# A seventh extra weight slot for the layer-0 expert stream: placement, turn length and landing counts

A Trainium2 kernel in raw Bass, reviewed for correctness before it was run.

## The reference

~~~python
import math
import jax, jax.numpy as jnp
from jax import lax
import numpy as np
D_MODEL = 1024
BATCH = 1
SEQ = 512
DEPTH = 2
CTX_LEN = 256
GRID_W = 64
HEAD_DIM = 64
N_HEADS_A = (D_MODEL // 2) // HEAD_DIM
N_KV_A = N_HEADS_A // 4
GQA_GROUP = N_HEADS_A // N_KV_A
WINDOW = 128
BLOCK = 128
BAND = BLOCK + 2 * WINDOW
CONV_CH = D_MODEL // 4
CONV_W = 3
DIFF_DIM = 32
N_HEADS_C = (D_MODEL // 4) // (2 * DIFF_DIM)
N_EXPERTS = 16
EXPERT_FF = D_MODEL
CAPACITY_FACTOR = 2
ROPE_THETA = 10000.0
EPS = 1e-6
NEG_INF = -1e30
A_Q = N_HEADS_A * HEAD_DIM
A_KV = N_KV_A * HEAD_DIM
C_QK = N_HEADS_C * 2 * DIFF_DIM
C_V = N_HEADS_C * 2 * DIFF_DIM
PROJ_SPLITS = (A_Q, A_KV, A_KV, CONV_CH, CONV_CH, CONV_CH, C_QK, C_QK, C_V)
PROJ_DIM = A_Q + 2 * A_KV + 3 * CONV_CH + 2 * C_QK + C_V
MIX_DIM = A_Q + CONV_CH + C_V
kernel_name = 'hybrid_parallel_heads_ec_moe_dit'
def _rmsnorm(x, g):
    xf = x.astype(jnp.float32)
    y = xf * lax.rsqrt(jnp.mean(xf * xf, axis=-1, keepdims=True) + EPS)
    return (y * g.astype(jnp.float32)).astype(x.dtype)
def _split_proj(p):
    outs, start = [], 0
    for w in PROJ_SPLITS:
        outs.append(p[..., start:start + w])
        start += w
    return outs
def _axial_angles(L, n):
    rows = L // GRID_W
    row = jnp.broadcast_to(jnp.arange(rows, dtype=jnp.float32)[:, None], (rows, GRID_W)).reshape(-1)
    col = jnp.broadcast_to(jnp.arange(GRID_W, dtype=jnp.float32)[None, :], (rows, GRID_W)).reshape(-1)
    inv = ROPE_THETA ** (-jnp.arange(0, n, 2, dtype=jnp.float32) / n)
    return row[:, None] * inv[None, :], col[:, None] * inv[None, :]
def _rotate(x, ang):
    shape = (1, ang.shape[0]) + (1,) * (x.ndim - 3) + (ang.shape[1],)
    cos = jnp.cos(ang).reshape(shape).astype(x.dtype)
    sin = jnp.sin(ang).reshape(shape).astype(x.dtype)
    x1, x2 = jnp.split(x, 2, axis=-1)
    return jnp.concatenate([x1 * cos - x2 * sin, x2 * cos + x1 * sin], axis=-1)
def _rope_2d(x):
    L, d = x.shape[1], x.shape[-1]
    ang_r, ang_c = _axial_angles(L, d // 2)
    xr, xc = jnp.split(x, 2, axis=-1)
    return jnp.concatenate([_rotate(xr, ang_r), _rotate(xc, ang_c)], axis=-1)
def _window_gqa(q, k, v, kc, vc, sink):
    B, L, H, dh = q.shape
    Lc = kc.shape[1]
    nblk = L // BLOCK
    qb = jnp.moveaxis((q * dh ** -0.5).reshape(B, nblk, BLOCK, N_KV_A, GQA_GROUP, dh), 1, 0)
    pad = ((0, 0), (WINDOW, WINDOW), (0, 0), (0, 0))
    kp = jnp.pad(k, pad)
    vp = jnp.pad(v, pad)
    sink_l = jnp.broadcast_to(sink.astype(jnp.float32).reshape(1, N_KV_A, GQA_GROUP, 1, 1),
                              (B, N_KV_A, GQA_GROUP, BLOCK, 1))
    def block(args):
        qi, i = args
        start = i * BLOCK
        kb = lax.dynamic_slice_in_dim(kp, start, BAND, axis=1)
        vb = lax.dynamic_slice_in_dim(vp, start, BAND, axis=1)
        qpos = start + jnp.arange(BLOCK)
        kpos = start - WINDOW + jnp.arange(BAND)
        ok = (jnp.abs(qpos[:, None] - kpos[None, :]) <= WINDOW) & (kpos >= 0)[None, :] & (kpos < L)[None, :]
        s_loc = jnp.einsum('bqkgd,bskd->bkgqs', qi, kb).astype(jnp.float32)
        s_loc = jnp.where(ok, s_loc, NEG_INF)
        s_ctx = jnp.einsum('bqkgd,bckd->bkgqc', qi, kc).astype(jnp.float32)
        p = jax.nn.softmax(jnp.concatenate([s_ctx, s_loc, sink_l], axis=-1), axis=-1).astype(v.dtype)
        return (jnp.einsum('bkgqc,bckd->bqkgd', p[..., :Lc], vc)
                + jnp.einsum('bkgqs,bskd->bqkgd', p[..., Lc:Lc + BAND], vb))
    out = lax.map(block, (qb, jnp.arange(nblk)))
    return jnp.moveaxis(out, 0, 1).reshape(B, L, H * dh)
def _ctx_gqa(qc, kc, vc, sink):
    B, Lc, H, dh = qc.shape
    qg = (qc * dh ** -0.5).reshape(B, Lc, N_KV_A, GQA_GROUP, dh)
    s = jnp.einsum('bqkgd,bckd->bkgqc', qg, kc).astype(jnp.float32)
    sink_l = jnp.broadcast_to(sink.astype(jnp.float32).reshape(1, N_KV_A, GQA_GROUP, 1, 1),
                              (B, N_KV_A, GQA_GROUP, Lc, 1))
    p = jax.nn.softmax(jnp.concatenate([s, sink_l], axis=-1), axis=-1)[..., :Lc].astype(vc.dtype)
    return jnp.einsum('bkgqc,bckd->bqkgd', p, vc).reshape(B, Lc, H * dh)
def _short_conv(h, gb, gc, w):
    L = h.shape[1]
    half = CONV_W // 2
    up = jnp.pad(gc * h, ((0, 0), (half, half), (0, 0)))
    y = sum(up[:, j:j + L] * w[j] for j in range(CONV_W))
    return gb * y
def _diff_weights(qi, K, lam):
    d = qi.shape[-1]
    s = jnp.einsum('bqhjd,bkhjd->bhjqk', qi * d ** -0.5, K).astype(jnp.float32)
    p = jax.nn.softmax(s, axis=-1)
    return p[:, :, 0] - lam * p[:, :, 1]
def _diff_attn_latent(q, k, v, kc, vc, lam):
    B, L, H, _, d = q.shape
    K = jnp.concatenate([kc, k], axis=1)
    V = jnp.concatenate([vc, v], axis=1)
    qb = jnp.moveaxis(q.reshape(B, L // BLOCK, BLOCK, H, 2, d), 1, 0)
    def block(qi):
        a = _diff_weights(qi, K, lam).astype(V.dtype)
        return jnp.einsum('bhqk,bkhe->bqhe', a, V)
    out = lax.map(block, qb)
    return jnp.moveaxis(out, 0, 1).reshape(B, L, H, 2 * d)
def _diff_attn_ctx(qc, kc, vc, lam):
    a = _diff_weights(qc, kc, lam).astype(vc.dtype)
    return jnp.einsum('bhqk,bkhe->bqhe', a, vc)
def _mixer(hx, hc, w_in, w_out, sink, conv_w, lam_p, subln, lam_init, need_ctx):
    B, L, _ = hx.shape
    Lc = hc.shape[1]
    qa, ka, va, cin, cb, cc, qd, kd, vd = _split_proj(hx @ w_in)
    qa_c, ka_c, va_c, cin_c, cb_c, cc_c, qd_c, kd_c, vd_c = _split_proj(hc @ w_in)
    ka_c = ka_c.reshape(B, Lc, N_KV_A, HEAD_DIM)
    va_c = va_c.reshape(B, Lc, N_KV_A, HEAD_DIM)
    ya = _window_gqa(_rope_2d(qa.reshape(B, L, N_HEADS_A, HEAD_DIM)),
                     _rope_2d(ka.reshape(B, L, N_KV_A, HEAD_DIM)),
                     va.reshape(B, L, N_KV_A, HEAD_DIM), ka_c, va_c, sink)
    yb = _short_conv(cin, cb, cc, conv_w)
    lp = lam_p.astype(jnp.float32)
    lam = jnp.exp(jnp.sum(lp[0] * lp[1])) - jnp.exp(jnp.sum(lp[2] * lp[3])) + lam_init
    kd_c = kd_c.reshape(B, Lc, N_HEADS_C, 2, DIFF_DIM)
    vd_c = vd_c.reshape(B, Lc, N_HEADS_C, 2 * DIFF_DIM)
    yd = _diff_attn_latent(_rope_2d(qd.reshape(B, L, N_HEADS_C, 2, DIFF_DIM)),
                           _rope_2d(kd.reshape(B, L, N_HEADS_C, 2, DIFF_DIM)),
                           vd.reshape(B, L, N_HEADS_C, 2 * DIFF_DIM), kd_c, vd_c, lam)
    yd = (_rmsnorm(yd, subln) * (1.0 - lam_init)).reshape(B, L, C_V)
    out_x = jnp.concatenate([ya, yb, yd], axis=-1) @ w_out
    if not need_ctx:
        return out_x, None
    yac = _ctx_gqa(qa_c.reshape(B, Lc, N_HEADS_A, HEAD_DIM), ka_c, va_c, sink)
    ybc = _short_conv(cin_c, cb_c, cc_c, conv_w)
    ydc = _diff_attn_ctx(qd_c.reshape(B, Lc, N_HEADS_C, 2, DIFF_DIM), kd_c, vd_c, lam)
    ydc = (_rmsnorm(ydc, subln) * (1.0 - lam_init)).reshape(B, Lc, C_V)
    out_c = jnp.concatenate([yac, ybc, ydc], axis=-1) @ w_out
    return out_x, out_c
def _ec_moe(h, router, w_gate, w_up, w_down):
    B, n, _ = h.shape
    cap = CAPACITY_FACTOR * n // N_EXPERTS
    aff = jax.nn.softmax((h @ router).astype(jnp.float32), axis=-1)
    g, idx = lax.top_k(jnp.swapaxes(aff, 1, 2), cap)
    bidx = jnp.arange(B)[:, None, None]
    xs = h[bidx, idx]
    a = jnp.einsum('becd,edf->becf', xs, w_gate)
    u = jnp.einsum('becd,edf->becf', xs, w_up)
    y = jnp.einsum('becf,efd->becd', jax.nn.silu(a) * u, w_down) * g[..., None].astype(h.dtype)
    return jnp.zeros_like(h).at[bidx, idx].add(y)
def setup_inputs(seed: int = 0) -> dict:
    key = jax.random.key(seed)
    ks = jax.random.split(key, 20)
    D = D_MODEL
    f32 = jnp.float32
    def nrm(k, shape, s):
        return jax.random.normal(k, shape, f32) * s
    return {
        'x': nrm(ks[0], (BATCH, SEQ, D), 1.0),
        'c': nrm(ks[1], (BATCH, D), 1.0),
        'ctx': nrm(ks[2], (BATCH, CTX_LEN, D), 1.0),
        'c_ctx': nrm(ks[3], (D,), 1.0),
        'w_ada': nrm(ks[4], (DEPTH, D, 6 * D), 0.5 * D ** -0.5),
        'b_ada': nrm(ks[5], (DEPTH, 6 * D), 0.02),
        'norm1': 1.0 + nrm(ks[6], (DEPTH, D), 0.02),
        'norm2': 1.0 + nrm(ks[7], (DEPTH, D), 0.02),
        'w_in': nrm(ks[8], (DEPTH, D, PROJ_DIM), D ** -0.5),
        'w_out': nrm(ks[9], (DEPTH, MIX_DIM, D), MIX_DIM ** -0.5),
        'attn_sink': nrm(ks[10], (DEPTH, N_HEADS_A), 0.5),
        'conv_w': nrm(ks[11], (DEPTH, CONV_W, CONV_CH), CONV_W ** -0.5),
        'diff_lambda': nrm(ks[12], (DEPTH, 4, DIFF_DIM), 0.1),
        'diff_subln': 1.0 + nrm(ks[13], (DEPTH, 2 * DIFF_DIM), 0.02),
        'router': nrm(ks[14], (DEPTH, D, N_EXPERTS), D ** -0.5),
        'w_gate': nrm(ks[15], (DEPTH, N_EXPERTS, D, EXPERT_FF), D ** -0.5),
        'w_up': nrm(ks[16], (DEPTH, N_EXPERTS, D, EXPERT_FF), D ** -0.5),
        'w_down': nrm(ks[17], (DEPTH, N_EXPERTS, EXPERT_FF, D), EXPERT_FF ** -0.5),
        'norm_final': 1.0 + nrm(ks[18], (D,), 0.02),
    }
def reference(x, c, ctx, c_ctx, w_ada, b_ada, norm1, norm2, w_in, w_out, attn_sink, conv_w,
              diff_lambda, diff_subln, router, w_gate, w_up, w_down, norm_final):
    silu_c = jax.nn.silu(c)
    silu_cc = jax.nn.silu(c_ctx)
    for l in range(DEPTH):
        need_ctx = l < DEPTH - 1
        mod_x = silu_c @ w_ada[l] + b_ada[l]
        mod_c = silu_cc @ w_ada[l] + b_ada[l]
        sh1, sc1, g1, sh2, sc2, g2 = jnp.split(mod_x[:, None, :], 6, axis=-1)
        csh1, csc1, cg1, csh2, csc2, cg2 = jnp.split(mod_c, 6, axis=-1)
        lam_init = 0.8 - 0.6 * math.exp(-0.3 * l)
        hx = _rmsnorm(x, norm1[l]) * (1.0 + sc1) + sh1
        hc = _rmsnorm(ctx, norm1[l]) * (1.0 + csc1) + csh1
        ox, oc = _mixer(hx, hc, w_in[l], w_out[l], attn_sink[l], conv_w[l], diff_lambda[l],
                        diff_subln[l], lam_init, need_ctx)
        x = x + g1 * ox
        hx2 = _rmsnorm(x, norm2[l]) * (1.0 + sc2) + sh2
        x = x + g2 * _ec_moe(hx2, router[l], w_gate[l], w_up[l], w_down[l])
        if need_ctx:
            ctx = ctx + cg1 * oc
            hc2 = _rmsnorm(ctx, norm2[l]) * (1.0 + csc2) + csh2
            ctx = ctx + cg2 * _ec_moe(hc2, router[l], w_gate[l], w_up[l], w_down[l])
    return _rmsnorm(x, norm_final)
_drawn_inputs = setup_inputs
def setup_inputs(seed=0):
    import zlib
    import numpy as np
    out = dict(_drawn_inputs(seed))
    spreads = {}
    factors = {'norm1': 5.367,
     'norm2': 6.235,
     'attn_sink': 8.0,
     'diff_subln': 190.915,
     'norm_final': 23.819,
     'diff_lambda': 2.739}
    for name, (base, spread) in spreads.items():
        noise = np.random.default_rng([zlib.crc32(name.encode()), seed]).standard_normal(out[name].shape)
        drawn = base * np.exp(spread * noise) if base else spread * noise
        out[name] = __import__('jax').numpy.asarray(drawn.astype(out[name].dtype))
    for name, factor in factors.items():
        out[name] = (out[name] * factor).astype(out[name].dtype)
    return out
~~~

## The kernel before

This version passed the check below.

Parts that the change does not touch are left out, as marked.

~~~python
import math
from contextlib import ExitStack
import numpy as np
import concourse.bass as bass
from concourse import mybir
F32 = mybir.dt.float32
F32R = mybir.dt.float32r
BF16 = mybir.dt.bfloat16
U32 = mybir.dt.uint32
ALU = mybir.AluOpType
ACT = mybir.ActivationFunctionType
AX_X = mybir.AxisListType.X
AX_XY = mybir.AxisListType.XY
P = 128
GRID_W = 64
ROPE_THETA = 10000.0
EPS = 1e-6
MASKED = -1e30
RING = 12
SLOT = 2048
HEAD = 64
DIFF = 32
CAPACITY_FACTOR = 2
CONV_W = 3
SMALL = 174
LAMBDAS = 256
def rope_tables(seq):
    pos = np.arange(seq)
    parts = []
    for dim in (HEAD, DIFF):
        half = dim // 2
        inv = (np.float32(ROPE_THETA) ** (-np.arange(0, half, 2, dtype=np.float32) / np.float32(half))).astype(np.float32)
        cos, sin = [], []
        for axis in ((pos // GRID_W).astype(np.float32), (pos % GRID_W).astype(np.float32)):
            ang = (axis[:, None] * inv[None, :]).astype(np.float32)
            c, s = np.cos(ang).astype(np.float32), np.sin(ang).astype(np.float32)
            cos += [c, c]
            sin += [-s, s]
        parts += [np.concatenate(cos, 1), np.concatenate(sin, 1)]
    tab = np.concatenate(parts, 1)
    return np.ascontiguousarray(tab.reshape(seq // P, P, -1).transpose(1, 0, 2))
def by_partition(w, rows, cols=None):
    k, n = w.shape[-2:]
    cols = cols or n
    lead = w.shape[:-2]
    w = w.reshape(*lead, k // (rows * P), rows, P, n // cols, cols)
    w = np.moveaxis(w, -2, -5) if cols < n else w[..., 0, :]
    return np.ascontiguousarray(np.swapaxes(w, -3, -2))
def small_columns(c, c_ctx, norm1, norm2, conv_w, diff_subln, b_ada, attn_sink, diff_lambda):
    rows = [a.reshape(-1, P) for a in (c, c_ctx, norm1, norm2, conv_w, np.tile(diff_subln, (1, 2)), b_ada)]
    flat = [np.broadcast_to(a.reshape(1, -1), (P, a.size)) for a in (attn_sink, diff_lambda)]
    return np.ascontiguousarray(np.concatenate([a.T for a in rows] + flat, 1))
def build_program(nc, x, ctx, w_ada, w_adat, w_ahead, c_rows, w_in, w_out, router, w_gate, w_up, w_down, norm_final, small_in, rope, numbers, out):
    DEPTH, D = w_adat.shape[0], x.shape[2]
    PROJ = 256 * w_in.shape[1]
    GROUPS = 12
    HEAD_GROUPS = w_ada.shape[1]
    SEQ, CTX = x.shape[1], ctx.shape[1]
    NX, NC = SEQ // P, CTX // P
    NB = NX + NC
    T = NB * P
    KD = D // P
    NE = router.shape[3]
    F = w_gate.shape[5]
    KF = F // P
    CAPX, CAPC = CAPACITY_FACTOR * SEQ // NE, CAPACITY_FACTOR * CTX // NE
    CAP = CAPX + CAPC
    HW = D // (2 * HEAD)
    NKV = HW // 4
    PAIRS = HW // 2
    HD = D // (8 * DIFF)
    NG = 2 * HD
    assert (D, F, KD, NX, NC, NE, HW, HD, PROJ) == (1024, 1024, 8, 4, 2, 16, 8, 4, 2304)
    assert (CAPX, CAPC) == (64, 32)
    UNITS_E = 12
    es = ExitStack()
    def sb(name, shape, dt=F32):
        return es.enter_context(nc.sbuf_tensor(name, shape, dt))
    def sem(name):
        return es.enter_context(nc.semaphore(name))
    res = nc.dram_tensor("residual", (T, D), F32, kind="Internal").ap()
    xnd = nc.dram_tensor("normed_rows", (T, D), F32, kind="Internal").ap()
    silu_row = nc.dram_tensor("silu_rows", (2, D), F32, kind="Internal").ap()
    ring = sb("ring", [P, RING, SLOT])
    arena_at = nc.sbuf_base
    arena = sb("arena", [P, 25360 + SLOT])
    BIG = 7680
    def area(off, *dims):
        n = int(np.prod(dims))
        ap = arena[:, off:off + n]
        if len(dims) == 2:
            ap = ap.rearrange("p (a b) -> p a b", a=dims[0])
        return ap
    hT = area(0, 8, T)
    convo = area(6144, 2, T)
    products = area(6144, 3 * D // 2).bitcast(BF16).rearrange("p (a k) -> p a k", a=3)
    qT = area(BIG, 4, T)
    kTd = area(BIG + 3072, 2, T)
    v_sb = area(BIG + 4608, NB, P)
    qd = [area(BIG + 5376, 2, T), ring[:, 9, 0:2 * T].rearrange("p (c m) -> p c m", c=2)]
    vd_sb = area(BIG + 6912, NB, 256)
    kd = area(BIG + 8448, 4, T // 2)
    KEY_HALVES = [(0, 1, 4), (2, 3, 5)]
    NPROB = 6
    prob = [area(BIG + 9984 + 769 * n, 769) for n in range(NPROB)]
    PT = [area(BIG + 14598, 6, P), area(BIG + 15366, 6, P)]
    PT += [ring[:, 11, 768 * n:768 * n + 768].rearrange("p (a m) -> p a m", a=6) for n in range(2)]
    dout = ring[:, 10, 0:2 * T].rearrange("p (c m) -> p c m", c=2)
    WK = BIG + 14592
    ropet = area(WK, NX, 192)
    rtmp = area(WK + 768, 512)
    rq = [area(WK + 1280 + 512 * n, 512) for n in range(2)]
    kraw = area(WK + 2304, P)
    rk = [area(WK + 2432 + 2 * P * n, 2 * P) for n in range(2)]
    kprod = area(WK + 2944, P)
    PADX, PADC = SEQ + 2, CTX + 2
    upad = area(BIG + 16134, 2, PADX + PADC)
    n_x = [area(BIG + at, D) for at in (7424, 8448, 10240)]
    n_n = [area(BIG + 11264 + D * n, D) for n in range(2)]
    n_j = area(BIG + 5376, D)
    AHEAD = 2
    ahead = area(BIG + 9472, AHEAD * P)
    ahead_no = area(BIG + 9728, AHEAD * P)
    o_x = [area(BIG + D * n, D) for n in range(3)]
    o_n = [area(BIG + 3072 + D * n, D) for n in range(2)]
    o_h = [area(BIG + 5120 + D * n, 8, P) for n in range(2)]
    g1row = [area(BIG + 7168, D), area(BIG + 8192, D)]
    o_t = area(BIG + 9216, D)
    held = [area(8192 + D * t, D) for t in range(NX)]
    h_n = [area(BIG + 9216 - D * n, D) for n in range(2)]
    MOE1 = BIG + 5120
    onehot = area(BIG + 4608, NX * P)
    last_onehot = area(MOE1 + 1536, NX * P)
    last_yg = area(MOE1 + 512, 512)
    END_BANKS = [(6, 7), (5, 4), (0, 1), (3, 2)]
    xg = [area(BIG + 10240, D), area(MOE1 + 1536, D)]
    sg = [area(BIG + 12032, F), area(MOE1 + 2560, 512)]
    hrow = [area(BIG + 13056, F), sg[1]]
    yg = [area(BIG + 14080, D), area(MOE1 + 3072, 512)]
    work = [area(BIG + 16384, 2 * P), area(MOE1 + 2560, 2 * P)]
    g2row = [area(BIG + 16640, D), area(MOE1 + 3840, 512)]
    AHEAD_SLOTS = 2
    ahead_w = [area(BIG + 10240 + SLOT * n, 2, D) for n in range(AHEAD_SLOTS)]
    ahead_c = area(BIG + 14336, 2, D)
    ahead_p = [area(at, D).bitcast(BF16).rearrange("p (a k) -> p a k", a=2) for at in (BIG + 16640, BIG + 7424)]
    sqd = area(BIG + 8448, 2, T)
    xs = [[area(BIG + 5120 + 8 * CAP * n, 8, CAP) for n in range(2)], [area(MOE1 + 8 * CAPX * n, 8, CAPX) for n in range(2)]]
    hTs = [area(BIG + 5120 + 16 * CAP, 6, P), area(MOE1 + 16 * CAPX, 4, P)]
    LATE = [SLOT * n for n in range(6)]
    EXTRA = [LATE, [BIG + 11536 + SLOT * n for n in range(4)] + LATE[0:4] + [BIG + 9488]]
    EARLY = [0, 4]
    UNDER_HT = 3
    assert UNDER_HT * SLOT == 8 * T
    assert DEPTH == 2
    ident = sb("ident", [P, P])
    identb = sb("identb", [P, P], BF16)
    masks = sb("masks", [P, 2, P], BF16)
    halves = sb("halves", [P, 2])
    LISTS = 80
    sel = sb("sel", [P, NE])
    eps = sb("eps", [P, 1])
    small = sb("small", [P, SMALL])
    pack = small[:, 0:62]
    bcol = small[:, 62:158].rearrange("p (l k) -> p l k", l=DEPTH)
    sinkb = small[:, 158:SMALL]
    sinkp = sinkb.bitcast(BF16)
    sink_rest = arena[:, LAMBDAS:LAMBDAS + 16]
    sink_piece = arena[:, LAMBDAS + 16:LAMBDAS + 24].bitcast(BF16)
    cs = sb("cs", [P, KD, 32])
    modrow = sb("modrow", [P, 512])
    lgpart = [modrow[:, P * n:P * n + P] for n in range(2)]
    modsum = sb("modsum", [P, 4, 2])
    mod = sb("mod", [P, DEPTH, 48, 2])
    acol = sb("acol", [P, DEPTH, 2, KD, 2])
    base_row = cs[:, 0, :].rearrange("p (s e) -> p s e", s=2)
    sel_ctx = cs[:, 1, 0:NE]
    shift_prod = cs[:, 2:6, :].rearrange("p a b -> p (a b)").rearrange("p (k e) -> p k e", k=KD)
    shift_part = cs[:, 6, :]
    lamr = arena[:, 0:LAMBDAS]
    lamp = sb("lamp", [P, DEPTH, 2, DIFF])
    lam2 = sb("lam2", [P, DEPTH, 2])
    nlam = sb("nlam", [P, DEPTH])
    sublc = sb("sublc", [P, DEPTH])
    stat = sb("stat", [P, 3, NB])
    smx = sb("smx", [P, 3, 8])
    rout = sb("rout", [P, DEPTH, KD, 2 * NE])
    aff = sb("aff", [P, NB, NE])
    affm = sb("affm", [P, 2, NB])
    afft = sb("afft", [P, 2, 96])
    vals = sb("vals", [LISTS, CAPX])
    idx = sb("idx", [LISTS, CAPX], U32)
    vpad = sb("vpad", [LISTS, P])
    ipad = sb("ipad", [LISTS, P])
    high = sb("high", [P, 2 * NE])
    first = sb("first", [P, NE])
    apart = sb("apart", [P, NE])
    token = sb("token", [P, NE])
    spread = sb("spread", [P, 4])
    gT = sb("gT", [P, 2, NE])
    iT = sb("iT", [CAP, NE], U32)
    jT = sb("jT", [P, 2, NE], U32)
    gcur = sb("gcur", [P, 2])
    gidx = sb("gidx", [CAP, 1], U32)
    cidx = sb("cidx", [CAPC, 1], U32)
    sidx = sb("sidx", [P, 2], U32)
    rootx = sb("rootx", [P, 1])
    perch = sb("perch", [1, 5, 2])
    psum = es.enter_context(nc.psum_tensor("psum", [P, 4096], F32))
    def bank(b, n=512, off=0):
        return psum[:, b * 512 + off:b * 512 + off + n]
    units = []
    where = {}
    def plan(key, srcs):
        where[key] = len(units)
        units.extend(srcs)
    def ada_units(l, g):
        return [(w_ada[l, g, h], 4) for h in range(2)]
    def win_units(l):
        order = [0, 1, 2, 6, 7, 8, 3, 5, 4]
        return [(w_in[l, j], 8) for j in order]
    def wout_units(l):
        return [(w_out[l, h], 2) for h in range(4)]
    LONG_UNITS, LONG_SLOTS = w_adat.shape[1], 5
    AHEAD_UNITS = w_ahead.shape[1]
    assert 4 * HEAD_GROUPS == 2 * AHEAD_UNITS == 4 * NX
    LONG_CHUNK = 4 * HEAD_GROUPS
    LONG_CHUNKS = 2 * LONG_UNITS
    assert LONG_CHUNK + LONG_CHUNKS == 4 * GROUPS
    for g in range(HEAD_GROUPS):
        plan(("ada", 0, g), ada_units(0, g))
    for l in range(DEPTH):
        win_all = win_units(l)
        plan(("winA", l), win_all[0:3])
        plan(("winD", l), win_all[3:6])
        for tile in range(3):
            plan(("winC", l, tile), win_all[6 + tile:7 + tile])
        plan(("wout", l), wout_units(l))
        turn = RING + len(EXTRA[l])
        plan(("exp", l), [None for m in range(UNITS_E * NE) if m % turn < RING])
    ahead_sum = sem("ahead_sum")
    ahead_landed = [sem(f"ahead_landed{s}") for s in range(AHEAD_SLOTS)]
    s_ahead_c = sem("ahead_c_rows")
    long_sum = sem("long_sum")
    long_landed = [sem(f"long_landed{s}") for s in range(LONG_SLOTS)]
    s_crow = sem("c_rows_loaded")
    s_crs = sem("c_rows_silu")
    s_crd = sem("silu_row_stored")
    free = sem("ring_free")
    landed = [sem(f"ring_landed{s}") for s in range(RING)]
    extra_landed = [sem(f"extra_landed{s}") for s in range(EARLY[1] + len(LATE))]
    TURN = [RING + len(x) for x in EXTRA]
    FIRST_IN_RING = 8
    def place_in_turn(l, u):
        if l == 0 or not FIRST_IN_RING <= u < RING + EARLY[l]:
            return u
        u -= FIRST_IN_RING
        return RING + u if u < EARLY[l] else FIRST_IN_RING + u - EARLY[l]
    def long_place(l, m):
        turn, u = divmod(m, TURN[l])
        u = place_in_turn(l, u)
        if u < RING:
            n = where[("exp", l)] + u
            return ring[:, n % RING, :], landed[n % RING], 16 * (n // RING + 1 + turn)
        x = u - RING
        at = EXTRA[l][x]
        if l == 0:
            return arena[:, at:at + SLOT], extra_landed[EARLY[1] + x], 16 * (turn + 1)
        loads = len(range(RING + x - EARLY[1], UNITS_E * NE, TURN[0])) if x >= EARLY[1] else 0
        return arena[:, at:at + SLOT], extra_landed[x], 16 * (turn + 1 + loads)
    spare = [long_place(DEPTH - 1, UNITS_E * (NE - 2) + 9 + n)[0][:, 0:D] for n in range(2)]
    FGAIN_UNIT = UNITS_E * (NE - 2) + 8
    fgain = long_place(DEPTH - 1, FGAIN_UNIT)[0][:, 0:D]
    def spent(n):
        beside = UNITS_E * NE - len(range(where[("exp", 0)], where[("winA", 1)]))
        return n + beside * (n >= where[("winA", 1)])
    def slot(n, k):
        return ring[:, n % RING, :].rearrange("p (k m) -> p k m", k=k)
    def long_slot(l, j):
        return ring[:, (where[("winC", l, 0)] + j) % RING, :].rearrange("p (a k) -> p a k", a=2)
    def c_row(l, s):
        return long_slot(l, LONG_SLOTS)[:, s, :]
    def long_streams(l):
        return 2 if l < DEPTH - 1 else 1
    def long_loaded(l, u):
        before = sum(len(range(u % LONG_SLOTS, LONG_UNITS, LONG_SLOTS)) for j in range(l))
        return long_landed[u % LONG_SLOTS], 16 * (before + u // LONG_SLOTS + 1)
    def long_summed(l, units):
        return long_sum, sum(LONG_CHUNKS * long_streams(j) for j in range(l)) + 2 * units * long_streams(l)
    LONG_A = [(0, 0, 4, 4, 5, 8, 8, 8), (0, 2, 2, 3, 3, 3, 4, 4)]
    LONG_D = [(7, 5, 5, 5, 5, 0, 0), (3, 3, 3, 2, 0, 0, 0)]
    for l in range(DEPTH):
        assert sum(LONG_A[l]) + sum(LONG_D[l]) == LONG_CHUNKS * long_streams(l)
    def arrive(e, n):
        e.wait_ge(landed[n % RING], 16 * (n // RING + 1))
    s_const = sem("const_made")
    s_cload = sem("const_loaded")
    s_lamr = sem("lambdas_then_router_loaded")
    s_cs = sem("silu_ready")
    s_row = sem("ada_row")
    s_adaT = sem("ada_transposed")
    s_col = sem("ada_col")
    s_lamx = sem("lambda_sums")
    dch = sem("dve_chain")
    ach = sem("act_chain")
    pch = sem("pool_chain")
    s_norm = [sem("norm_scales1"), sem("norm_scales2")]
    s_lam = sem("lambda_ready")
    s_nf = sem("final_gain_loaded")
    s_num = sem("first_then_all_numbers_loaded")
    f_sum = sem("final_summed")
    last_lat = sem("last_latents_down")
    lat_yg = sem("last_latents_gated")
    ahead_mm = sem("ahead_rows_summed")
    ahead_x = sem("ahead_rows_complete")
    first_in = [sem(f"first_in{j}") for j in range(3)]
    first_tab = sem("first_rope_table")
    lead_in = [sem(f"lead_in{j}") for j in range(3)]
    f_rms = sem("final_rms")
    f_out = sem("final_scaled")
    s_end = sem("out_stored")
    chains = {"d": 0, "a": 0, "p": 0}
    def dlink(e, ins):
        chains["d"] += 1
        ins.then_inc(dch, 1)
        e.wait_ge(dch, chains["d"])
    def alink(e, ins):
        chains["a"] += 1
        ins.then_inc(ach, 1)
        e.wait_ge(ach, chains["a"])
    def plink(e, ins):
        chains["p"] += 1
        ins.then_inc(pch, 1)
        e.wait_ge(pch, chains["p"])
    def nq(l):
        return NB if l < DEPTH - 1 else NX
    class Step:
        pass
    def attention(l):
        steps = []
        for kind in "DW":
            for b in range(nq(l)):
                for n in range(HD):
                    st = Step()
                    st.kind, st.b, st.n, st.i = kind, b, n, len(steps)
                    if b >= NX:
                        st.blocks = list(range(NX, NB))
                    elif kind == "D":
                        st.blocks = [j for half in KEY_HALVES for j in half]
                    else:
                        st.blocks = list(range(NX, NB)) + [j for j in (b - 1, b, b + 1) if 0 <= j < NX]
                    st.keys = P * len(st.blocks)
                    st.width = st.keys + (kind == "W")
                    st.pair = b * 2 + n // 2 if kind == "D" else 2 * nq(l) + b * 4 + n
                    st.closes = kind == "W" or n % 2 == 1
                    st.pt = [st.i % 4] if kind == "D" else [2 * (st.i % 2), 2 * (st.i % 2) + 1]
                    steps.append(st)
        return steps
    def narrow(st):
        return st.kind == "W" and len(st.blocks) == NC
    def scores_at(st, x):
        return 1024 * x + (512 * (st.i % 2) if narrow(st) else 0)
    def half_keys(st):
        return st.keys // 2
    def scored(st, x):
        s0 = scores_at(st, x)
        if st.kind == "W":
            return psum[:, s0:s0 + st.width]
        return psum[:, s0:s0 + 1024].rearrange("p (h k) -> p h k", h=2)[:, :, 0:half_keys(st)]
    def key_place(t):
        h = int(t in KEY_HALVES[1])
        return h, P * KEY_HALVES[h].index(t)
    def turned_at(st, x):
        return 2048 + x * st.keys
    def values_at(st):
        return 3584
    SQUARES_AT, SQUARE_CHUNKS = 1, 4
    def square_columns(l, c):
        n = nq(l) * P // 2
        return c % 2, slice(c // 2 * n, c // 2 * n + n), n
    def square_chunk(l, st):
        c = st.i - 4 * nq(l) - SQUARES_AT
        return square_columns(l, c) if st.kind == "W" and 0 <= c < SQUARE_CHUNKS else None
    SHIFT_MADE, SHIFT_SPREAD = 2, 3
    def shift_columns(l):
        return NE if l == DEPTH - 1 else 2 * NE
    ATT = [attention(l) for l in range(DEPTH)]
    def conv_plan(l):
        if l == DEPTH - 1:
            cuts = [(0, 3, 6, 8)] * 4 + [(0, 4, 8), (0, 2, 4, 6, 8)]
            return [(j, "main", range(a, b)) for j in range(6) for a, b in zip(cuts[j], cuts[j][1:])]
        plan = [(j, "main", ks) for j in range(6) for ks in (range(4), range(4, 8))]
        plan += [(j, "ctx", ks) for j in range(6) for ks in (range(4), range(4, 8))]
        for skipped in (14, 16):
            plan.insert(skipped, (None, None, range(0)))
        return plan
    def conv_piece(l, i):
        plan = conv_plan(l)
        return plan[i] if 0 <= i < len(plan) else (None, None, range(0))
    def ends(ks):
        return len(ks) > 0 and ks[-1] == KD - 1
    def conv_results(l, i):
        return sum(ends(ks) for _, _, ks in conv_plan(l)[:max(i, 0)])
    def reader_before(l, i):
# ... lines 404 to 408 left out
    LISTS_AT = 3840
# ... lines 410 to 442 left out
    SIGNALS = [signals(l) for l in range(DEPTH)]
# ... lines 444 to 451 left out
    LS = [Layer(l) for l in range(DEPTH)]
# ... lines 453 to 492 left out
    PAIR_LOOPS = (NE - 2) // 2
    def expert_loads(l, e):
        return ([(0, 0)] if e == 0 else []) + [(1, e)] + ([(0, e + 1)] if e < NE - 1 else []) + [(2, e)]
    def unit_no(l, e, m):
        return e * UNITS_E + (spent(where[("exp", l)]) + m)
    def body_experts(eng, written_out=False):
        yield 0, 0
# ... lines 500 to 511 left out
    def _(sp):
        def load(n):
            if n >= RING:
                sp.wait_ge(free, spent(n) - RING + 1)
            src, k = units[n]
            sp.dma_start(slot(n, k), src).then_inc(landed[n % RING], 16)
        def load_long_ada(l, u):
            if u >= LONG_SLOTS:
# ... lines 520 to 525 left out
        for l in range(DEPTH):
            base = where[("exp", l)]
            while n < base:
# ... lines 529 to 543 left out
                if n == where[("winD", l)]:
                    sp.wait_ge(free, spent(where[("winC", l, 0)] + LONG_SLOTS) - RING + 1)
                    if l == 0:
                        sp.dma_start(long_slot(l, LONG_SLOTS),
# ... lines 548 to 566 left out
            def load_long(which, expert, m0):
                for q in range(4):
                    m = m0 + q
                    dst, sem_of, _ = long_place(l, m)
                    if m < TURN[l] and place_in_turn(l, m) < RING:
                        sp.wait_ge(free, spent(base) + place_in_turn(l, m) + 1 - RING)
                    elif m >= TURN[l]:
                        sp.wait_ge(free, spent(base) + m + 1 - TURN[l])
                    if l < DEPTH - 1 and m == RING + EARLY[l] - 1:
                        sp.wait_ge(*LS[l]("gl", 16))
                    if m == RING + EARLY[l]:
                        sp.wait_ge(free, spent(where[("wout", l)]) + 4)
                    if m == RING + EARLY[l] + UNDER_HT:
                        if l < DEPTH - 1:
                            sp.wait_ge(*LS[l]("gat", 32))
# ... lines 582 to 584 left out
                            for j in range(2):
                                sp.wait_ge(*LS[l](f"stn{j}", 16 * len(range(j, nq(l), 2))))
                    if l == DEPTH - 1 and m == TURN[l] - 1:
                        for j in range(2):
                            sp.wait_ge(*LS[l](f"stn{j}", 16 * len(range(j, nq(l), 2))))
# ... lines 590 to 597 left out
        sp.wait_ge(free, spent(where[("exp", DEPTH - 1)]) + FGAIN_UNIT + 1)
        sp.wait_ge(*long_place(DEPTH - 1, UNITS_E * NE - 1)[1:])
        sp.dma_start(fgain, norm_final.rearrange("(a n) -> a n", a=1).broadcast_to([P, D])).then_inc(s_nf, 16)
        for t in range(NX):
# ... lines 602 to 605 left out
    def _(pool):
# ... lines 607 to 632 left out
        for l in range(DEPTH):
            L = LS[l]
# ... lines 635 to 641 left out
            for t in range(NB):
                if t >= 3:
                    pool.wait_ge(*L("xn", t - 2))
                if t == 3 and l == 0:
                    pool.wait_ge(landed[(where[("winA", 0)] + 2) % RING], 16)
                if t >= 3:
                    pool.dma_start(n_x[t % 3], rows(t)).then_inc(L[f"nx{t % 3}"], 16)
# ... lines 649 to 793 left out
    def _(act):
# ... lines 795 to 802 left out
        for l in range(DEPTH):
            L = LS[l]
# ... lines 805 to 888 left out
            for i in range(len(steps) + 2):
                j, part, ks = conv_piece(l, i - 1)
                if ends(ks) and j < 2:
                    act.wait_ge(*conv_done(l, j, part))
                    at, n = (1, SEQ) if part == "main" else (PADX + 1, CTX)
                    act.activation(upad[:, j, at:at + n], bank(6, n), ACT.Copy).then_inc(L["ce"], 1)
                if i < len(steps):
                    exponent(steps[i], 0)
                    exponent(steps[i], 1)
                if i >= 2:
# ... lines 899 to 902 left out
                    for x, buf in enumerate(st.pt):
                        at, n = turned_at(st, x), len(st.blocks)
                        ins = act.activation(PT[buf][:, 0:n, :],
                                             psum[:, at:at + n * P].rearrange("p (a m) -> p a m", a=n), ACT.Copy)
                    ins.then_inc(L["c4"], 1)
            act.wait_ge(*L("dss", SQUARE_CHUNKS))
# ... lines 909 to 960 left out
            for e, _ in body_experts(act):
                silu(e, unit_no(l, e, UP) if isinstance(e, int) and e == 0
                     else unit_no(l, e, GATE + 4 - UNITS_E))
            silu(NE - 1, unit_no(l, NE - 1, GATE + 4 - UNITS_E))
            act.activation(rootx[:], eps[:], ACT.Sqrt)
        for t in range(NX):
# ... lines 967 to 971 left out
    def _(pe):
# ... lines 973 to 975 left out
        def kept_awake(n):
            for _ in range(n):
                mm(bank(6).rearrange("p (a m) -> p a m", a=4), identb[:], identb[:].unsqueeze(1).broadcast_to([P, 4, P]),
                   start=True, stop=True)
        def ada_mm(gi, at=0):
            l, g = ada_order[gi]
            if gi:
                pe.wait_ge(s_row, gi)
            for h in range(2):
                n = where[("ada", l, g)] + h
                arrive(pe, n)
                for j in range(4):
                    ins = mm(psum[32 * j:32 * j + 32, at:at + 512], cs[:, 4 * h + j, :], slot(n, 4)[:, j, :], start=h == 0,
                             stop=h == 1)
                ins.then_inc(free, 1)
# ... lines 991 to 1012 left out
        for l in range(DEPTH):
            L = LS[l]
            last = l == DEPTH - 1
            for i in range(NB + 2):
                if i < NB:
# ... lines 1018 to 1021 left out
                    inside_first = t == 1
                    if (t or l) and not inside_first:
                        turn_block(l, t)
                if 1 <= i <= NB:
# ... lines 1026 to 1046 left out
                if i >= 2:
# ... lines 1048 to 1052 left out
                    if t >= 1:
                        if not (last and t >= NX):
                            pe.wait_ge(*L("ke", t))
                        elif t > NX:
# ... lines 1057 to 1103 left out
            def scores(st):
# ... lines 1105 to 1124 left out
                if len(near) == 3:
                    pieces += [(512, P, t0 + 256)]
                for at, n, k0 in pieces:
                    for x in range(2):
                        s0 = scores_at(st, x) + at
                        rows = slice(64 * x, 64 * x + 64)
                        mm(psum[:, s0:s0 + n], qT[rows, st.n, toks(st.b)], kTd[rows, st.n // 2, k0:k0 + n], start=True,
                           stop=at == 0)
                for x in range(2):
                    s0 = scores_at(st, x)
# ... lines 1135 to 1144 left out
            def beside(i):
                j, part, ks = conv_piece(l, i)
                if part:
# ... lines 1148 to 1156 left out
                    if ends(ks):
                        if cc and part == ("main" if last else "ctx"):
                            ins.then_inc(free, 1)
                        else:
                            ins.then_inc(L["cm" if part == "main" else "cx"], 1)
            def turn(st):
                pe.wait_ge(*L("scaled", st.i + 1))
                if st.i:
# ... lines 1165 to 1167 left out
                for x in range(len(st.pt)):
                    at = turned_at(st, x)
                    for m in range(len(st.blocks)):
                        ins = tr(psum[:, at + m * P:at + (m + 1) * P], prob[(2 * st.i + x) % NPROB][:, m * P:(m + 1) * P],
                                 ident[:])
                ins.then_inc(L["T"], 1)
# ... lines 1174 to 1210 left out
            for i in range(len(steps) + 3):
# ... lines 1212 to 1219 left out
                if 2 <= i < len(steps) + 2:
                    turn(steps[i - 2])
                if i == len(steps) + 2:
                    first_gates(0, range(4, 8))
                if i >= 3 and steps[i - 3].kind == "W":
                    values(steps[i - 3])
                if not last and 0 <= len(steps) - 2 - i < 4:
                    c = 3 - (len(steps) - 2 - i)
                    first_gates(1, range(2 * c, 2 * c + 2))
# ... lines 1229 to 1233 left out
            def second_gates():
                pe.wait_ge(*L("x1", nq(l) - 1))
                for k in range(KD):
                    r0, c0 = 64 * (k // 4), (k % 4) * P
                    ins = mm(psum[r0:r0 + CAPX, c0:c0 + P], mod[:, l, 40 + k, 0:1].broadcast_to([P, CAPX]),
                             ident[:], start=True, stop=True)
                if not last:
                    for k in range(KD):
                        r0, c0 = 32 * (k // 2), 512 + (k % 2) * P
# ... lines 1243 to 1295 left out
            def slots_across(g):
                pe.wait_ge(*L("pad", g + 1))
                for r0 in list_groups(l)[g][2]:
                    at = across_at(l, r0)
                    mm(psum[:, at:at + NE], vpad[r0:r0 + NE, :], sel[r0:r0 + NE, :], start=True, stop=True)
                    ins = mm(psum[:, at + NE:at + 2 * NE], ipad[r0:r0 + NE, :], sel[r0:r0 + NE, :], start=True, stop=True)
                ins.then_inc(L["rows"], 1)
            for i in range(nq(l) + 1):
# ... lines 1304 to 1315 left out
                if i >= 1:
                    turned_rows(i - 1)
                sooner = i == NX and not last
                if i < nq(l):
                    mixed_rows(i, range(2, 3 if sooner else 4))
# ... lines 1321 to 1329 left out
                if i == NX + 2:
# ... lines 1331 to 1335 left out
                    logit_parts(i - 1)
                if i >= 1 and not sooner:
                    logits(i - 1)
                if i < nq(l):
# ... lines 1340 to 1356 left out
            def product(e, m0, b, lhs, lhs_c, between=None):
                for q in range(4):
                    if q == 2 and between:
                        between(e)
                    weights, sem_of, value = long_place(l, UNITS_E * e + m0 + q)
                    pe.wait_ge(sem_of, value)
                    for kk in range(2):
# ... lines 1364 to 1392 left out
            def part_of(e, m0, b, lhs, latents, before=None):
                for q in range(4):
                    weights, sem_of, value = long_place(l, UNITS_E * e + m0 + q)
                    pe.wait_ge(sem_of, value)
                    for kk in range(2):
# ... lines 1398 to 1401 left out
                        for j in range(4):
# ... lines 1403 to 1406 left out
                            else:
                                ins = mm(psum[r0:r0 + 32, (b + 1) * 512:(b + 1) * 512 + 256], lhs(k),
                                         w[:, j * 256:(j + 1) * 256], start=k == 0, stop=k == KD - 1)
                    if not latents:
                        ins.then_inc(free, 1)
                return ins
# ... lines 1413 to 1453 left out
            for e, par in body_experts(pe, written_out=True):
                if e or last:
                    turn_rows(e + 1)
                    with_sums = last and e
# ... lines 1458 to 1498 left out
            def rows_ahead(k):
                blk = k // 2 + AHEAD - 4
                if k % 2 or blk < 0:
                    return
                pe.wait_ge(lat_yg, 1)
# ... lines 1504 to 1512 left out
    def _(dve):
# ... lines 1514 to 1596 left out
        def normed(l, t):
            L = LS[l]
# ... lines 1599 to 1609 left out
        def swap_sin(src, n, dim, tab, tmp):
            h = dim // 4
            S = tab[:, dim:2 * dim]
# ... lines 1613 to 1619 left out
        for l in range(DEPTH):
            L = LS[l]
# ... lines 1622 to 1624 left out
            for i in range(NB + 2):
# ... lines 1626 to 1635 left out
                if 1 <= i <= NB and i - 1 < NX:
# ... lines 1637 to 1643 left out
                    C = swap_sin(bank(2 + t % 2), HW, HEAD, tab, rtmp)
# ... lines 1645 to 1663 left out
            for i in range(NB + 1):
                long_sums(l, sum(LONG_A[l]) + sum(LONG_D[l][:i]), LONG_D[l][i])
                if i < NX:
# ... lines 1667 to 1673 left out
                    C = swap_sin(bank(2 + t % 2), 16, DIFF, ropet[:, t, 2 * HEAD:], rtmp)
# ... lines 1675 to 1678 left out
                if i >= 1:
                    t = i - 1
                    dve.wait_ge(*L("tb", t + 1))
                    h, at = key_place(t)
                    heads = kd[HEAD * h:HEAD * h + HEAD, :, at:at + P].rearrange("p (a x) m -> p x a m", x=2)
                    for x in range(2):
                        ins = dve.tensor_copy(heads[:, x], psum[HEAD * x:HEAD * x + HEAD, 3584:3840]
# ... lines 1686 to 1697 left out
            def router_made():
# ... lines 1699 to 1701 left out
                for s in range(1 if last else 2):
                    dlink(dve, tt(shift_prod, plain, mod[:, l, 24:32, s:s + 1].broadcast_to([P, KD, NE]), ALU.mult))
                    dlink(dve, dve.tensor_reduce(shift_part[:, NE * s:NE * s + NE], shift_prod.rearrange("p k e -> p e k"),
                                                 axis=AX_X, op=ALU.add))
                if not last:
                    dve.tensor_reduce(sel_ctx, ident[:].rearrange("p (j e) -> p e j", j=4)[:, NE:2 * NE, :], axis=AX_X, op=ALU.add)
                    dlink(dve, tt(rout[:, l, :, NE:2 * NE], plain, acol[:, l, 1, :, 1:2].broadcast_to([P, KD, NE]), ALU.mult))
# ... lines 1709 to 1779 left out
            for c in range(SQUARE_CHUNKS):
# ... lines 1781 to 1783 left out
                stt(hT[:, 6 + cc, cols], dout[:, cc, cols], sublc[:, l:l + 1], sqd[:, cc, cols], ALU.mult, ALU.mult
                    ).then_inc(L["dnorm"], 1)
            if not last:
                dve.wait_ge(*L("dnorm", SQUARE_CHUNKS))
                dve.tensor_copy(g1row[1], bank(gates_at(1), D)).then_inc(L["gxe"], 1)
# ... lines 1789 to 1864 left out
            for t in range(nq(l)):
# ... lines 1866 to 1889 left out
                if t == nq(l) - 1:
                    dve.wait_ge(*L("ort", t + 1))
                    dve.reciprocal(stat[:, 2, t:t + 1], stat[:, 1, t:t + 1]).then_inc(L["orc"], 1)
                if not last and t < NX:
                    ahead_sums(2 * t)
                    if t < NX - 1:
# ... lines 1896 to 1994 left out
            for e, par in body_experts(dve):
                first_one = isinstance(e, int) and e == 0
                if not first_one:
                    rows_out(e - 1, unit_no(l, e, DOWN + 4 - UNITS_E))
                rows_in(e + 1, 1 - par)
                if last and not first_one:
                    summed(e - 1, 0)
                gated(e, unit_no(l, e, UP + 4))
                if last and not first_one:
                    summed(e - 1, 1)
                hidden_out(e)
            e = NE - 1
            if last:
                rows_out(e - 1, unit_no(l, e, DOWN + 4 - UNITS_E))
                gated(e, unit_no(l, e, UP + 4))
                hidden_out(e)
            else:
                rows_out(e - 1, unit_no(l, e, DOWN + 4 - UNITS_E))
                dve.wait_ge(*L("xtl", 2))
                dve.wait_ge(*L("silu", e + 1))
# ... lines 2015 to 2059 left out
_INS = ["x", "ctx", "w_ada", "w_adat", "w_ahead", "c_rows", "w_in", "w_out", "router", "w_gate", "w_up", "w_down", "norm_final"]
_SMALL = ["c", "c_ctx", "norm1", "norm2", "conv_w", "diff_subln", "b_ada", "attn_sink", "diff_lambda"]
HEAD_COLUMNS = 2048
# ... lines 2063 to 2065 left out
def kernel(**inputs):
# ... lines 2067 to 2085 left out
    args = [nc.dram_tensor(n, a.shape, mybir.dt.from_np(a.dtype), kind="ExternalInput").ap()
            for n, a in arrays.items()]
    args.append(nc.dram_tensor("out_y", shape, F32, kind="ExternalOutput").ap())
# ... lines 2089 to 2092 left out
~~~

## The change

The expert weights of layer 0 stream through twelve ring slots and six arena slots. The change adds the last 2048 columns of the arena, which only layer 1 used before, as a seventh extra slot for layer 0, so its turn grows from 18 to 19 units. The new slot needs nothing to be freed first, so it is filled ninth in the turn, by the early-place rule layer 1 already follows. Landing counts of the shared semaphores are adjusted so that layer 1 continues from where layer 0 left them.

~~~diff
--- before.py
+++ after.py
@@ -146,10 +146,10 @@
     sqd = area(BIG + 8448, 2, T)
     xs = [[area(BIG + 5120 + 8 * CAP * n, 8, CAP) for n in range(2)], [area(MOE1 + 8 * CAPX * n, 8, CAPX) for n in range(2)]]
     hTs = [area(BIG + 5120 + 16 * CAP, 6, P), area(MOE1 + 16 * CAPX, 4, P)]
     LATE = [SLOT * n for n in range(6)]
-    EXTRA = [LATE, [BIG + 11536 + SLOT * n for n in range(4)] + LATE[0:4] + [BIG + 9488]]
-    EARLY = [0, 4]
+    EXTRA = [[BIG + 11536 + SLOT * 3] + LATE, [BIG + 11536 + SLOT * n for n in range(4)] + LATE[0:4] + [BIG + 9488]]
+    EARLY = [1, 4]
     UNDER_HT = 3
     assert UNDER_HT * SLOT == 8 * T
     assert DEPTH == 2
     ident = sb("ident", [P, P])
@@ -250,9 +250,9 @@
     extra_landed = [sem(f"extra_landed{s}") for s in range(EARLY[1] + len(LATE))]
     TURN = [RING + len(x) for x in EXTRA]
     FIRST_IN_RING = 8
     def place_in_turn(l, u):
-        if l == 0 or not FIRST_IN_RING <= u < RING + EARLY[l]:
+        if not FIRST_IN_RING <= u < RING + EARLY[l]:
             return u
         u -= FIRST_IN_RING
         return RING + u if u < EARLY[l] else FIRST_IN_RING + u - EARLY[l]
     def long_place(l, m):
@@ -263,10 +263,12 @@
             return ring[:, n % RING, :], landed[n % RING], 16 * (n // RING + 1 + turn)
         x = u - RING
         at = EXTRA[l][x]
         if l == 0:
-            return arena[:, at:at + SLOT], extra_landed[EARLY[1] + x], 16 * (turn + 1)
-        loads = len(range(RING + x - EARLY[1], UNITS_E * NE, TURN[0])) if x >= EARLY[1] else 0
+            return arena[:, at:at + SLOT], extra_landed[EARLY[1] + x - 1], 16 * (turn + 1)
+        loads = len(range(RING + x - EARLY[1] + 1, UNITS_E * NE, TURN[0])) if x >= EARLY[1] else 0
+        if x == EARLY[1] - 1:
+            loads = len(range(FIRST_IN_RING, UNITS_E * NE, TURN[0]))
         return arena[:, at:at + SLOT], extra_landed[x], 16 * (turn + 1 + loads)
     spare = [long_place(DEPTH - 1, UNITS_E * (NE - 2) + 9 + n)[0][:, 0:D] for n in range(2)]
     FGAIN_UNIT = UNITS_E * (NE - 2) + 8
     fgain = long_place(DEPTH - 1, FGAIN_UNIT)[0][:, 0:D]
~~~

## The check

The check is the build for the chip, then a run in the instruction-level simulator with its race detector on. The run must end, and the outputs must be finite and agree with the reference within bounds. The ways it can end:

A. it passes
B. a data race: two accesses to the same memory (SBUF, PSUM or DRAM) that nothing orders, a PSUM bank conflict among them
C. a semaphore race: a wait that different increments can meet, or an increment or clear that is not ordered with a wait and can change what the wait sees
D. deadlock or hang: instructions wait on each other for ever, whether the build finds the cycle, the simulator stops, or the run times out
E. NaN or inf turns up in an output or on the way
F. wrong values: finite, but they differ from the reference by more than the check allows
G. a read of memory that was never written or still holds another tile's data, or an access out of bounds
H. the build refuses the kernel: no space, an operand or instruction that the hardware rules do not allow, or a check of the builder such as low-precision accumulation
I. the chip stops the program with an error

## The review, before the run

**Bounds and sharing of the new slot.** `BIG+11536+SLOT*3` is 25360, and it ends at 27408, the arena's exact width. The highest other users visible are `upad`, ending at 25358, and `g2row[0]`, ending at 25344. The first layer-0 load, at m=8, therefore needs no wait. Safe.

**Placement.** In layer 0, u=8 goes to place 12, u=9..12 go to places 8..11, and u≥13 is unchanged. This is one-to-one. The `gl` wait moves to m=12, which is still place 11. The `wout` wait moves to m=13, still `LATE[0]`. Safe.

**Landing semaphores.**
- Layer-0 x=0 uses `extra_landed[3]`, and x=1..6 use 4..9. Ten semaphores exist.
- For layer-1 x=3, `range(8,192,19)` gives 10 prior loads.
- For x=4..8, the starts 13..17 also give 10 each.
- All of these match the layer-0 loads. Safe.

**Ring reuse after layer 0.** 192 = 10·19+2, so 122 units use the ring, where 132 did before. `spent` adds 70. The first layer-1 load waits until units 0..180 are done, and its slot last held unit 173. The eleventh and twelfth loads wait for units 190 and 191, their exact occupants. Safe.

**Ring alignment in layer 1.** This place deserves the least trust. 132 is a multiple of 12, but 122 is 2 modulo 12. The assertion `4 * HEAD_GROUPS == ... == 4 * NX` gives 8 ada units, so `where[("exp",0)]` is 21. `where[("winA",1)]` moves from 153 (slot 9) to 143 (slot 11).

| layer 1 | before | after |
|---|---|---|
| winA | 9,10,11 | 11,0,1 |
| winD | 0,1,2 | 2,3,4 |
| winC | 3,4,5 | 5,6,7 |
| `long_slot` j=0..4 | 3..7 | 5..9 |
| `c_row` | 8 | 10 |
| wout | 6..9 | 8..11 |

Three scratch buffers have fixed slot numbers: `qd[1]` is `ring[:, 9, 0:2 * T]`, `dout` is slot 10, and `PT[2:4]` is slot 11. In the old layout slots 9..11 held winA, whose use ends before the diff-projection loop writes `qd`. Now slot 9 is the fifth buffer of the streamed `w_adat` units.

Timing in layer 1:
- There are 16 long units of two chunks each, and units 4, 9 and 14 use j=4, which is slot 9.
- `LONG_A[1]` sums to 21 chunks, so unit 9 is finished near the end of the A loop and unit 14 may be loaded from then on.
- `LONG_D[1]` is (3,3,3,2,...). Chunks 28 and 29, unit 14, are read in the D loop only at i=2.
- That loop begins handling transposed block t=0 at i=1 (`dve.wait_ge(*L("tb", t + 1))`). The code writing `qd` is not shown, but the diff queries are transposed beside the keys there.

So writes to the front of slot 9 are due while unit 14 is still arriving or unread. Before i=2, DVE has waited only for units 12 and 13. `long_landed[4]` at unit 14's value is not yet awaited. The Trainium skill's page on DMA bandwidth and descriptors says only the full completion count shows that data has landed, and the waits for units 12 and 13, which are loaded before unit 14, do not order this DMA. The DMA write and the `qd[1]` write are unordered. Depending on the timing, one can overwrite the other, spoiling layer 1's modulation or its queries.

`wout` has a similar exposure. Its units now fall in slots 9, 10 and 11 (`qd[1]`, `dout`, `PT`), where before only its last unit reached slot 9. `load` waits on `free` alone, which does not count scratch readers. The omitted lines may guard slot 9, but guards tied to the old unit positions would not cover 10 and 11.

**Numerics, shapes, dtypes.** Unchanged. `spare` and `fgain` use layer-1 places in the arena and do not move. DVE and ACT expert waits count `free` units only, so they do not depend on turn length.

Chances: A 9%, B 72%, C 3%, D 4%, E 2%, F 8%, G 1%, H 1%, I 0%.

Forecast: B

## The result

The version failed with a data race.

~~~text
RaceCondition: Single-core race (core 0)
WRITE(ring) without proper synchronization with prior op WRITE(ring) that updates long_landed4 to 96, but this WRITE only waited on long_landed4 >= 80. The prior op is SDMA packets on HWDGE queue of SP (qSPDynamicHW) engines 0,1,2,3,4,5,6,7,8,9,10,11,12,13,14,15 (#257 on engine 0).
Prior Instruction I-549 :  SP DMACopy wait:S[long_sum]>=84 out=[dt.float32@ring_set+18432:[[24576, 128], [1, 2048]]] in=[dt.float32@in_w_adat_set+7864320:[[2048, 128], [1, 2048]]] queue=qSPDynamicHW mode=Copy oob_is_err=True cce_op=AluOpType.bypass single_packet=False ant_dge_precooked=True  update:S[long_landed4]+=16
Current Instruction I-2133 : ACT Activation out=[dt.float32@ring_set+18432:[[24576, 64], [768, 2], [1, 128]]] in=[dt.float32@psum_set+265216:[[4096, 64], [1, 256]], 0, 0.1767766952966369, 0] func=ActivationFunctionType.Copy 
~~~

## The repair

A later version passed the same check. Against the failing version:

~~~diff
--- before.py
+++ after.py
@@ -202,18 +202,19 @@
     gcur = sb("gcur", [P, 2])
     gidx = sb("gidx", [CAP, 1], U32)
     cidx = sb("cidx", [CAPC, 1], U32)
     sidx = sb("sidx", [P, 2], U32)
     rootx = sb("rootx", [P, 1])
     perch = sb("perch", [1, 5, 2])
     psum = es.enter_context(nc.psum_tensor("psum", [P, 4096], F32))
     def bank(b, n=512, off=0):
         return psum[:, b * 512 + off:b * 512 + off + n]
+    ODD_UNITS = UNITS_E * NE - 2
     units = []
     where = {}
     def plan(key, srcs):
         where[key] = len(units)
         units.extend(srcs)
     def ada_units(l, g):
         return [(w_ada[l, g, h], 4) for h in range(2)]
     def win_units(l):
         order = [0, 1, 2, 6, 7, 8, 3, 5, 4]
@@ -230,19 +231,19 @@
         plan(("ada", 0, g), ada_units(0, g))
     for l in range(DEPTH):
         win_all = win_units(l)
         plan(("winA", l), win_all[0:3])
         plan(("winD", l), win_all[3:6])
         for tile in range(3):
             plan(("winC", l, tile), win_all[6 + tile:7 + tile])
         plan(("wout", l), wout_units(l))
         turn = RING + len(EXTRA[l])
-        plan(("exp", l), [None for m in range(UNITS_E * NE) if m % turn < RING])
+        plan(("exp", l), [None for m in range(UNITS_E * NE) if m % turn < RING and not (l == 0 and m >= ODD_UNITS)])
     ahead_sum = sem("ahead_sum")
     ahead_landed = [sem(f"ahead_landed{s}") for s in range(AHEAD_SLOTS)]
     s_ahead_c = sem("ahead_c_rows")
     long_sum = sem("long_sum")
     long_landed = [sem(f"long_landed{s}") for s in range(LONG_SLOTS)]
     s_crow = sem("c_rows_loaded")
     s_crs = sem("c_rows_silu")
     s_crd = sem("silu_row_stored")
     free = sem("ring_free")
@@ -251,29 +252,30 @@
     TURN = [RING + len(x) for x in EXTRA]
     FIRST_IN_RING = 8
     def place_in_turn(l, u):
         if not FIRST_IN_RING <= u < RING + EARLY[l]:
             return u
         u -= FIRST_IN_RING
         return RING + u if u < EARLY[l] else FIRST_IN_RING + u - EARLY[l]
     def long_place(l, m):
         turn, u = divmod(m, TURN[l])
-        u = place_in_turn(l, u)
+        u = RING + m - ODD_UNITS if l == 0 and m >= ODD_UNITS else place_in_turn(l, u)
         if u < RING:
             n = where[("exp", l)] + u
             return ring[:, n % RING, :], landed[n % RING], 16 * (n // RING + 1 + turn)
         x = u - RING
         at = EXTRA[l][x]
         if l == 0:
             return arena[:, at:at + SLOT], extra_landed[EARLY[1] + x - 1], 16 * (turn + 1)
         loads = len(range(RING + x - EARLY[1] + 1, UNITS_E * NE, TURN[0])) if x >= EARLY[1] else 0
         if x == EARLY[1] - 1:
             loads = len(range(FIRST_IN_RING, UNITS_E * NE, TURN[0]))
+        loads += x in (EARLY[1] - 1, EARLY[1])
         return arena[:, at:at + SLOT], extra_landed[x], 16 * (turn + 1 + loads)
     spare = [long_place(DEPTH - 1, UNITS_E * (NE - 2) + 9 + n)[0][:, 0:D] for n in range(2)]
     FGAIN_UNIT = UNITS_E * (NE - 2) + 8
     fgain = long_place(DEPTH - 1, FGAIN_UNIT)[0][:, 0:D]
     def spent(n):
         beside = UNITS_E * NE - len(range(where[("exp", 0)], where[("winA", 1)]))
         return n + beside * (n >= where[("winA", 1)])
     def slot(n, k):
         return ring[:, n % RING, :].rearrange("p (k m) -> p k m", k=k)
@@ -566,18 +568,21 @@
             wv = [w[l] for w in (w_gate, w_up, w_down)]
             sp.wait_ge(*LS[l]("AV", 6 * nq(l)))
             sp.wait_ge(*LS[l]("dnorm", SQUARE_CHUNKS))
             def load_long(which, expert, m0):
                 for q in range(4):
                     m = m0 + q
                     dst, sem_of, _ = long_place(l, m)
                     if m < TURN[l] and place_in_turn(l, m) < RING:
                         sp.wait_ge(free, spent(base) + place_in_turn(l, m) + 1 - RING)
+                    elif l == 0 and m >= ODD_UNITS:
+                        reused = m - TURN[l] + (FIRST_IN_RING if m == ODD_UNITS else RING + EARLY[l] - 1)
+                        sp.wait_ge(free, spent(base) + reused + 1)
                     elif m >= TURN[l]:
                         sp.wait_ge(free, spent(base) + m + 1 - TURN[l])
                     if l < DEPTH - 1 and m == RING + EARLY[l] - 1:
                         sp.wait_ge(*LS[l]("gl", 16))
                     if m == RING + EARLY[l]:
                         sp.wait_ge(free, spent(where[("wout", l)]) + 4)
                     if m == RING + EARLY[l] + UNDER_HT:
                         if l < DEPTH - 1:
                             sp.wait_ge(*LS[l]("gat", 32))
~~~

## Which parts matter

Each of these was run through the same check:

- only the part of the repair at lines 211 to 211 (from `units = []`) of the failing version: failed with a data race, as before
- only the part of the repair at lines 271 to 271 (from `return arena[:, at:at + SLOT], extra_landed[x], 16 * (turn + 1 + loads`) of the failing version: failed with a data race, as before
- the repair without its part at lines 239 to 239 (from `plan(("exp", l), [None for m in range(UNITS_E * NE) if m % turn < RING`) of the failing version: failed with a data race, as before
- the repair without its part at lines 260 to 260 (from `u = place_in_turn(l, u)`) of the failing version: failed with a data race, as before
- the repair without its part at lines 271 to 271 (from `return arena[:, at:at + SLOT], extra_landed[x], 16 * (turn + 1 + loads`) of the failing version: failed with a data race ("RaceCondition: Single-core race (core 0) / READ(arena) without proper synchronization with prior op WRITE(arena) that updates extra_landed3 to 192, but this READ only waited on extra_landed3 >= 176. The prior op is SDMA packets on HWDGE queue of SP (qSPDynamicHW) engines 0,1,2,3,4,5,6,7,8,9,10,11,12,13,14,15 (#277 on engine 0). / Prior Instruction I-589 :  SP DMACopy out=[dt.float32@arena_set+25360:[[27408, 128], [1, 2048]]] in=[dt.float32@in_w_gate_set+18612224:[[2048, 128], [1, 2048]]] queue=qSPDynamicHW mode=Copy oob_is_err=True cce_op=AluOpType.bypas")
- the repair without its part at lines 575 to 575 (from `elif m >= TURN[l]:`) of the failing version: failed with a data race ("RaceCondition: Single-core race (core 0) / WRITE(arena) without proper synchronization with prior op WRITE(arena) that updates extra_landed3 to 160, but this WRITE only waited on extra_landed3 >= 144. Both are SDMA packets (numbered per (queue, engine) ring, over the whole run, in the order their producers registered them): prior is packets on HWDGE queue of SP (qSPDynamicHW) engines 0,1,2,3,4,5,6,7,8,9,10,11,12,13,14,15 (#222 on engine 0); current is packets on HWDGE queue of SP (qSPDynamicHW) engines 0,1,2,3,4,5,6,7,8,9,10,11,12,13,14,15 (#233 on engin")

## Why

**The fault.** `EXTRA[0]` grows from six places to seven, so `TURN[0]` goes from 18 to 19. The plan line `[None for m in range(UNITS_E * NE) if m % turn < RING]` then counts 122 ring units for layer 0 instead of 132. Since 132 is a multiple of `RING` (12) and 122 is not, every later ring index moves by two slots modulo 12.

`where[("exp", 0)]` is 21, so layer 1's `winA` starts at 143 (slot 11) where it used to start at 153 (slot 9). `winC` starts at 149, so `long_slot(1, 0..4)` becomes slots 5 to 9 in place of 3 to 7. Slot 9 is also scratch under a fixed number: `qd = [..., ring[:, 9, 0:2 * T]...]`.

**The message, by number.**
- `ring_set+18432` is 9·2048, the start of slot 9.
- The source offset 7864320 is 30·262144, which is 16·1+14: unit 14 of layer 1 in `w_adat`.
- Unit 14 uses buffer 14 mod 5 = 4. Its value is 16·(3+2+1) = 96, and 80 is unit 9's value.
- Its load waits for `long_sum` ≥ 84, which is 64+2·10. That means units 0 to 9 of layer 1 are summed, so this wait reaches no further than the buffer's previous occupant, unit 9.
- I-2133 is an ACT copy scaled by 0.17677 (32^-0.5). It writes two rows of 128 columns with stride 768, starting at column 0: token block 0 of `qd[1]`.

ACT's waits reach only `long_landed4` ≥ 80, so nothing orders its write after the DMA of unit 14. DVE reads unit 14 as chunks 28 and 29. `LONG_A[1]` covers 21 chunks and `LONG_D[1]` adds three per trip, so that read comes at i=2 of the D loop.

**The repair.** `ODD_UNITS` is 190. Line 239 drops units 190 and 191 from the ring plan, leaving 120 ring units. `winA` of layer 1 then starts at 141, slot 9 again, and the long buffers return to slots 3 to 7, clear of `qd[1]`. This removes the shared bytes. It is a cure and does not merely quiet the checker. Without line 239 the run fails as before.

The other parts make those two units live elsewhere:
- Line 260 puts them in extra places 0 and 1. Without it the plan has no ring entries for them, yet they still take ring slots 9 and 10. By the code, unit 190 would bring `landed[9]` to 192, which is also the value layer 1's first `winA` unit waits for. The run without line 260 is a data race, but its message is not printed.
- Line 575 makes their loads wait for the places' last occupants, units 179 and 184. Without it the load of unit 190 waits only for unit 171 and races with the tenth load (`extra_landed3` to 160).
- Line 271 adds one load to layer 1's counts on `extra_landed[3]` and `[4]`. Without it a read waits for 176, layer 0's eleventh load, when its own data brings 192.

The last two are new obligations created by moving the units. They are needed with line 239 but are not the cause of the first failure. Line 211 is only the definition, and alone it changes nothing. Line 271 alone does not help either.

**Not settled.** After the change `c_row(1, s)` also lies in slot 10 (`dout`), and `wout` lies in slots 8 to 11. Whether these would race too is not shown, because the printed message covers one pair only. The ACT lines that write `qd` are left out, so its exact waits are known only from the message.

## On a chip

Yes, it can do harm on a chip: ACT and a DMA write the same bytes of slot 9 unordered, so layer 1's queries can be overwritten by weights, or unit 14 by queries before DVE sums it. This rests on the code and on the Trainium skill's page "DMA: Bandwidth & Descriptors", which says data has landed only once the DMA's full semaphore count has arrived; how often the timing would go wrong was not measured.

## The review in hindsight

The forecast was right, and so was the cause. The deciding step was "132 is a multiple of 12, but 122 is 2 modulo 12", followed by the table of layer-1 slots and the comparison with buffers that name their ring slot by number. That led to "Now slot 9 is the fifth buffer of the streamed `w_adat` units" and to unit 14 against `qd[1]`, which is the very pair that the tool reports, with the semaphore `long_landed[4]` named as well.

One detail was looser than it needed to be. "Before i=2, DVE has waited only for units 12 and 13" argues from DVE's waits, whereas the writer was ACT; the lines that write `qd` are left out, so this could not be read off. By the counts in `LONG_A[1]` and `LONG_D[1]`, DVE has also summed chunks 0 to 26 by then, so its waits cover units 0 to 13 and not 12 and 13 alone. The conclusion did not depend on either point.

The further exposure of `wout` in slots 9 to 11 was raised as a suspicion and is still unproved. `c_row` in slot 10 appears in the table but its overlap with `dout` was not argued.

## What to carry to other kernels

When a change alters how many units pass through a ring, compute the total modulo the ring size and re-derive the slot of every later user, layers away included. Compare those slots with any scratch buffer that names a ring slot by a fixed number. When units are moved to restore the alignment, also move their free-waits and the later landing counts on the shared semaphores: leaving out either of these raised a fresh data race here.
